# A change to a kernel

A Trainium2 kernel in raw Bass. Each change is traced through the code before it is run; then its result is given, and at the end why.

## The inputs

From the reference program:

~~~python
D_MODEL = 1024
BATCH = 1
SEQ = 1024
DEPTH = 2
CHUNK = 64
N_Q_HEADS = 8
N_KV_HEADS = 2
GROUP = N_Q_HEADS // N_KV_HEADS
HEAD_DIM = 64
WINDOW = 128
WINDOW_CHUNKS = WINDOW // CHUNK
ROPE_THETA = 500000.0
ROT_DIM = HEAD_DIM // 4
N_HG_HEADS = 4
HG_KEY_DIM = 128
HG_VAL_DIM = 128
D_FF = 2816
CONV_WIDTH = 3
EPS = 1e-6
MASK_VALUE = -1e30
MAX_POS_OFFSET = 8192
ATT_Q = N_Q_HEADS * HEAD_DIM
ATT_KV = N_KV_HEADS * HEAD_DIM
HG_K = N_HG_HEADS * HG_KEY_DIM
HG_V = N_HG_HEADS * HG_VAL_DIM
SPLIT_1 = ATT_Q
SPLIT_2 = SPLIT_1 + ATT_KV
SPLIT_3 = SPLIT_2 + ATT_KV
SPLIT_4 = SPLIT_3 + HG_K
SPLIT_5 = SPLIT_4 + HG_K
SPLIT_6 = SPLIT_5 + HG_V
SPLIT_7 = SPLIT_6 + HG_V
D_IN = SPLIT_7 + 2 * D_MODEL
kernel_name = "hybrid_swa_sink_hgrn2_convglu"
_drawn_inputs = setup_inputs
def setup_inputs(seed: int = 0) -> dict:
    key = jax.random.key(seed)
    ks = jax.random.split(key, 20)
    f32 = jnp.float32
    nrm = lambda k, shape, scale: jax.random.normal(k, shape, f32) * scale
    x = jax.random.normal(ks[0], (BATCH, SEQ, D_MODEL), f32)
    offset = jax.random.randint(ks[1], (BATCH, 1), 0, MAX_POS_OFFSET, dtype=jnp.int32)
    positions = offset + jnp.arange(SEQ, dtype=jnp.int32)[None, :]
    return {
        "x": x,
        "positions": positions,
        "norm1_g": 1.0 + nrm(ks[2], (DEPTH, D_MODEL), 0.02),
        "w_in": nrm(ks[3], (DEPTH, D_MODEL, D_IN), D_MODEL ** -0.5),
        "q_norm_g": 1.0 + nrm(ks[4], (DEPTH, HEAD_DIM), 0.02),
        "k_norm_g": 1.0 + nrm(ks[5], (DEPTH, HEAD_DIM), 0.02),
        "sinks": nrm(ks[6], (DEPTH, N_Q_HEADS), 1.0),
        "lb_logits": nrm(ks[7], (DEPTH, HG_K), 0.5),
        "hg_norm_g": 1.0 + nrm(ks[8], (DEPTH, HG_VAL_DIM), 0.02),
        "w_branch_a": nrm(ks[9], (DEPTH, ATT_Q, D_MODEL), ATT_Q ** -0.5),
        "w_branch_b": nrm(ks[10], (DEPTH, HG_V, D_MODEL), HG_V ** -0.5),
        "w_out": nrm(ks[11], (DEPTH, D_MODEL, D_MODEL), D_MODEL ** -0.5),
        "norm2_g": 1.0 + nrm(ks[12], (DEPTH, D_MODEL), 0.02),
        "w_up": nrm(ks[13], (DEPTH, D_MODEL, 2 * D_FF), D_MODEL ** -0.5),
        "conv_w": nrm(ks[14], (DEPTH, CONV_WIDTH, D_FF), CONV_WIDTH ** -0.5),
        "conv_b": nrm(ks[15], (DEPTH, D_FF), 0.01),
        "w_down": nrm(ks[16], (DEPTH, D_FF, D_MODEL), D_FF ** -0.5),
    }
def setup_inputs(seed=0):
    import zlib
    import numpy as np
    out = dict(_drawn_inputs(seed))
    spreads = {}
    factors = {'norm1_g': 3.647,
     'q_norm_g': 8.0,
     'k_norm_g': 8.0,
     'sinks': 8.0,
     'lb_logits': 3.405,
     'hg_norm_g': 6.074,
     'norm2_g': 2.807,
     'conv_b': 7.912}
    for name, (base, spread) in spreads.items():
        noise = np.random.default_rng([zlib.crc32(name.encode()), seed]).standard_normal(out[name].shape)
        drawn = base * np.exp(spread * noise) if base else spread * noise
        out[name] = __import__('jax').numpy.asarray(drawn.astype(out[name].dtype))
    for name, factor in factors.items():
        out[name] = (out[name] * factor).astype(out[name].dtype)
    return out
~~~

## The kernel

This version passes the check below. Parts that the changes do not touch are left out, as marked.

~~~python
import concourse.bass as bass
import concourse.mybir as mybir
import numpy as np
F32 = mybir.dt.float32
F32R = mybir.dt.float32r
I32 = mybir.dt.int32
U8 = mybir.dt.uint8
ALU = mybir.AluOpType
ACT = mybir.ActivationFunctionType
AX = mybir.AxisListType
ds = bass.ds
P = 128
SEQ, D, DEPTH = 1024, 1024, 2
CHUNK, HD, NQ, NKV = 64, 64, 8, 2
ROT = HD // 4
NH = 4
DFF = 2816
EPS = 1e-6
THETA = 500000.0
NEG = -1e30
HALF = SEQ // 2
NB = SEQ // P
KT = D // P
FT = DFF // P
PAIRS = NQ // 2
COL_K, COL_V = 512, 640
COL_HQ, COL_HF, COL_HI, COL_HG, COL_GA, COL_GB = 768, 1280, 1792, 2304, 2816, 3840
PG1, PG2, PHG, PLB, PQG, PKG, PCW, PCB = 0, 8, 16, 17, 21, 22, 23, 89
NROW = 111
POML, PSINK, NPAR = 111, 115, 123
C_ID, C_ONES, C_BLK, C_ROT, C_MASK, C_FREQ, C_LEV = 0, 128, 256, 384, 512, 896, 897
NCONST = C_LEV + 7 * P
LEVELS = (0, 32, 16, 8, 4, 2, 1)
W_QK, W_HEAD, W_MERGE, W_OUT, W_FFN, W_LAYER = 0, 6, 22, 46, 54, 120
O_HEAD, O_MERGE, O_OUT, O_FFN, O_LAYER = 6, 22, 54, 62, 194
B_PRO, B_NORM1, B_QK, B_HEAD, B_NORM2, B_LAYER = 18, 0, 2, 24, 128, 130
HG_USES = 12
HEAD_USES = 2 * HG_USES + 2
CONST_LOADS, PARAM_LOADS = 16 * 3, 16 * 11 * DEPTH
HIDDEN_GROUPS = FT // 2
MERGED = [(j, half) for half in range(2) for j in range(KT - 1)] + [(KT - 1, half) for half in range(2)]
TINY = 2.0 ** -63
# ... lines 43 to 71 left out
    def __init__(self, eng, sem, rnd, size):
        self.eng, self.sem, self.base, self.size, self.n = eng, sem, rnd * size, size, 0
    def __call__(self, ins):
        self.n += 1
        ins.then_inc(self.sem, 1)
        self.eng.wait_ge(self.sem, self.base + self.n)
    def end(self):
        assert self.n == self.size, (self.sem, self.n, self.size)
def apart(eng, sem):
    eng.wait_ge(sem, 1)
def taken_before(l, o, par):
    return 1 + l * O_LAYER + o - par
def taken(l, o, par, half):
    return taken_before(l, o, par) + half + 1
def used(l, w, n):
    return 8 * (l * W_LAYER + w) + n
def use(l, b):
    return B_PRO + l * B_LAYER + b
def qk_sum_use(i):
    return B_QK + 2 + 2 * max(2 * i - 1, 0)
def qk_rotate_use(i):
    return B_QK + 2 + 2 * min(2 * i + 2, 9)
def head_use(t):
    return B_HEAD + 2 + HEAD_USES * t
def token_major_use(t):
    return B_HEAD + HEAD_USES * t
def halves(t, c):
    return t.rearrange("p (b two c) -> p b two c", two=2, c=c)
def build(nc, A, out):
    R1 = 16512
    R2 = R1 + 32768
    R3 = R2 + 65536
    R4 = R3 + 65536
    def at(name, off, shape, dt=F32):
        return nc.alloc_sbuf_tensor_at(name, [P] + list(shape), dt, offset=off)
    XT = at("x_t", R1, [KT, SEQ])
    MG = at("merged", R1, [KT, SEQ])
    KF = at("k_feat", R1, [P + SEQ])
    VT = at("v_tok", R1 + 4608, [NB + 1, P])
    CUM = at("cum", R1 + 9216, [SEQ])
    QS = at("hg_q", R1 + 13312, [SEQ])
    KK = at("hg_k", R1 + 17408, [SEQ])
    IT = at("hg_i_tok", R1 + 21504, [NB, P])
    TMP = at("evac", R1 + 25600, [SEQ])
    STATE = at("state", R1 + 29696, [5, P])
    EL = at("exp_last", R1 + 32256, [SEQ // CHUNK])
    HH = at("h_hi", R2, [KT, SEQ], F32R)
    HL = at("h_lo", R2 + 32768, [KT, SEQ], F32R)
    XIN = at("x_in", R2, [NB, D])
    AH = at("a_hi", R3, [4, SEQ], F32R)
    AL = at("a_lo", R3 + 16384, [4, SEQ], F32R)
    GH = at("g_hi", R3 + 32768, [4, SEQ], F32R)
    GL = at("g_lo", R3 + 49152, [4, SEQ], F32R)
    QF = at("q_feat", R3, [4, SEQ])
    OF = at("o_feat", R3 + 32768, [4, SEQ])
    GATE = at("gate", R3 + 49152, [4, SEQ])
    QR = [at(f"qk_raw{i}", R3 + x, [SEQ]) for i, x in enumerate((32768, 45056))]
    SQ = [at(f"qk_sq{i}", R3 + x, [SEQ]) for i, x in enumerate((36864, 61440))]
    T2 = at("qk_rotated", R3 + 40960, [SEQ])
    QKR = at("qk_rs", R3 + 28672, [SEQ])
    ROPE = at("rope", R3 + 53248, [2, SEQ])
    NSQ = at("norm_sq", R3 + 32768, [4, HALF])
    NACC = at("norm_sum", R3 + 40960, [SEQ])
    NRS = at("norm_rs", R3 + 45056, [SEQ])
    NHF = at("norm_h", R3 + 49152, [2, HALF])
    ANG = [at(f"ang{i}", R3 + 4096 * i, [SEQ]) for i in range(5)]
    POSI = at("pos_i", R3 + 20480, [SEQ], I32)
    PROW = at("par_rows", R3 + 24576, [2, P])
    LEVF = at("level_f", R3 + 28672, [896])
    OUTB = at("out_rows", R3, [2, D])
    UH = at("u_hi", R3, [2, 2, SEQ], F32R)
    UL = at("u_lo", R3 + 16384, [2, 2, SEQ], F32R)
    CB = at("conv_in", R3 + 32768, [2, SEQ + 2])
    CO = at("conv_out", R3 + 41088, [2, SEQ])
    UF = at("u_f", R3 + 49280, [2, SEQ])
    r = R4
    def more(name, shape, size, dt=F32):
        nonlocal r
        r += size
        return at(name, r - size, shape, dt)
    RAW = more("w_raw", [2, SEQ], 8192)
    WH = more("w_hi", [2, SEQ], 8192, F32R)
    WL = more("w_lo", [2, SEQ], 8192, F32R)
    CONST = more("consts", [C_LEV], 3616)
    LEVM = more("level_masks", [7, P], 896, U8)
    PARA = more("par_all", [DEPTH, NPAR], 992)
    PAR = more("par", [NPAR], 512)
    SA = at("sig", r, [2, SEQ])
    E = more("decay", [3, HALF], 6144)
    ST = more("s_t", [4, P], 2048)
    QE = more("q_decayed", [HALF], 2048)
    KE = more("k_decayed", [HALF], 2048)
    QB = more("q_block", [P], 512)
    PR = more("probs", [2, 2 * P], 2048)
    PT = more("probs_t", [4, P], 2048)
    GA = [at(f"gates_{i}", x, [1, SEQ]) for i, x in enumerate((R1, R1 + 4096, R1 + 25600, r - 4096))]
    STAT = more("stats", [16], 64)
    SMALL = more("small", [32], 128)
    assert r <= 229344, r
    IDENT, ONES = CONST[:, C_ID:C_ID + P], CONST[:, C_ONES:C_ONES + P]
    FREQ = CONST[:, C_FREQ:C_FREQ + 1]
    BLK, ROTM = CONST[:, C_BLK:C_BLK + P], CONST[:, C_ROT:C_ROT + P]
    G = [nc.alloc_psum_tensor(f"gemm{i}", [P, 512], F32) for i in range(4)]
    SC = nc.alloc_psum_tensor("scores", [P, 512], F32)
    PX = nc.alloc_psum_tensor("probs_x", [P, 512], F32)
    SM = [nc.alloc_psum_tensor(f"small_ps{i}", [P, 512], F32) for i in range(2)]
    XS = nc.dram_tensor("x_spill", [P, KT, SEQ], F32, kind="Internal")
    RS = nc.dram_tensor("rope_spill", [P, 2, SEQ], F32, kind="Internal")
# ... lines 180 to 190 left out
    s_sr = sem("small_read")
# ... lines 192 to 209 left out
    s_qb = sem("q_block_ready")
    s_as = sem("att_scores")
# ... lines 212 to 231 left out
    s_osd = sem("hg_o_sd")
# ... lines 233 to 249 left out
    def _(sp):
# ... lines 251 to 267 left out
        for b in range(2):
            sp.dma_start(XIN[:, 4 * b:4 * b + 4, :], x_rows[:, 4 * b:4 * b + 4, :]).then_inc(s_xin[b], 16)
        def load(l, w, slot, parts, waited=False):
            assert len(parts) == 3
            if not waited:
                apart(sp, s_mg)
                sp.wait_ge(s_rawfree, l * W_LAYER + w + 1)
            for dst, src in parts:
                sp.dma_start(dst, src).then_inc(s_raw[slot], 16)
        def columns(l, w, slot, name, col):
            dst = RAW[:, slot, :].rearrange("p (k c) -> p k c", k=KT)
            src = A[name][l].rearrange("(k p) n -> p k n", p=P)
            load(l, w, slot, [(dst[:, a:b, :], src[:, a:b, ds(col, P)]) for a, b in ((0, 3), (3, 6), (6, 8))])
# ... lines 281 to 300 left out
            def branches(w, slot, j):
                dst = RAW[:, slot, :].rearrange("p (k c) -> p k c", k=KT)
                wa = A["w_branch_a"][l].rearrange("(g t p) n -> g p t n", g=2, t=PAIRS)
                wb = A["w_branch_b"][l].rearrange("(k p) n -> p k n", p=P)
                load(l, w, slot, [(dst[0:HD, 0:4, :], wa[0][:, :, ds(j * P, P)]),
                                  (dst[HD:P, 0:4, :], wa[1][:, :, ds(j * P, P)]),
                                  (dst[:, 4:8, :], wb[:, :, ds(j * P, P)])])
# ... lines 308 to 327 left out
            def up(g, w):
                for i in range(2):
                    columns(l, w + 2 * i, 0, "w_up", (2 * g + i) * P)
                    columns(l, w + 2 * i + 1, 1, "w_up", (2 * g + i) * P + DFF)
            def down(g, w):
                for h in range(2):
                    dst = RAW[:, h, :].rearrange("p (k n) -> p k n", k=2)
                    src = A["w_down"][l].rearrange("(k p) n -> p k n", p=P)
                    c = h * HALF
                    load(l, w + h, h, [(dst[:, 0:1, :], src[:, ds(2 * g, 1), c:c + HALF]),
                                    (dst[:, 1:2, 0:256], src[:, ds(2 * g + 1, 1), c:c + 256]),
                                    (dst[:, 1:2, 256:HALF], src[:, ds(2 * g + 1, 1), c + 256:c + HALF])])
# ... lines 340 to 348 left out
        for b in range(NB):
            sp.wait_ge(s_sr, use(DEPTH, 2 * b + 1) + 1)
            sp.dma_start(out_rows[b], OUTB[:, b % 2, :]).then_inc(s_out[b % 2], 16)
        for i in range(2):
# ... lines 353 to 358 left out
        def split(w, slot):
            pool.wait_ge(s_raw[slot], 24 * (w - slot) + 48)
            pool.tensor_tensor(WH[:, slot, :], RAW[:, slot, :], ONES[:, 0:1].to_broadcast([P, SEQ]),
                               ALU.mult).then_inc(s_whi, 1)
            pool.wait_ge(s_whi, w + 1)
            pool.tensor_tensor(WL[:, slot, :], RAW[:, slot, :], WH[:, slot, :].bitcast(F32),
                               ALU.subtract).then_inc(s_split, 1)
            pool.wait_ge(s_split, w + 1)
            pool.tensor_tensor(SMALL[:, 2:3], SMALL[:, 0:1], SMALL[:, 1:2], ALU.add).then_inc(s_rawfree, 1)
# ... lines 368 to 375 left out
    def _(pe):
        pe.wait_ge(s_const, CONST_LOADS)
        pe.wait_ge(s_params, PARAM_LOADS)
        for b in range(B_PRO):
            if b >= 2:
                pe.wait_ge(s_sr, b - 1)
            bank = SM[b % 2]
            if b < 2:
# ... lines 384 to 392 left out
        def small(l, b, par):
            pe.wait_ge(s_sr, use(l, b) - 1)
            return SM[par]
        def passes(slot, xh, xl, half, weights, dst, marks, part=None):
            steps = [(a, x, k) for k in range(len(weights))
                     for a, x in ((WH, xh), (WH, xl), (WL, xh))]
            total = len(steps)
            lo, hi = (0, total) if part is None else (part * total // 2, (part + 1) * total // 2)
            for n in range(lo, hi):
                a, x, k = steps[n]
                mm = pe.matmul(dst, a[:, slot, weights[k]], x(k, half), start=(n == 0),
                               stop=(n == total - 1))
                if (n + 1) * marks % total == 0:
                    mm.then_inc(s_gemm, 1)
        def moving(t):
            return lambda k, half: t[:, k, half * HALF:(half + 1) * HALF]
        whole = [slice(k * P, (k + 1) * P) for k in range(KT)]
        def tile(l, w, slot, o, par, half, part=None):
            if part in (None, 0) and half == 0:
                pe.wait_ge(s_split, l * W_LAYER + w + 1)
                pe.wait_ge(s_taken[par], taken_before(l, o, par))
            passes(slot, moving(HH), moving(HL), half, whole, G[2 * par + half][:, :], 4, part)
        def norm_sum(l, n, b):
            for half in range(2):
                pe.wait_ge(s_acc, (2 * l + n) * 14 + 7 * (half + 1))
                bank = small(l, b + half, half)
                pe.matmul(bank[:, :], ONES, NACC[:, half * HALF:(half + 1) * HALF],
                          start=True, stop=True).then_inc(s_sw, 1)
        def qk_sum(l, i):
            for half in range(2):
                bank = small(l, qk_sum_use(i) + half, half)
                pe.wait_ge(s_qkq, l * 10 + 2 * i + half + 1)
                pe.matmul(bank[:, :], BLK, SQ[i % 2][:, half * HALF:(half + 1) * HALF],
                          start=True, stop=True).then_inc(s_sw, 1)
        def qk_rotate(l, i):
            pe.wait_ge(s_qkn, l * 5 + i + 1)
            for half in range(2):
                bank = small(l, qk_rotate_use(i) + half, half)
                pe.matmul(bank[:, :], ROTM, QR[i % 2][:, half * HALF:(half + 1) * HALF],
                          start=True, stop=True).then_inc(s_sw, 1)
        def to_token_major(l, b, src):
            for half in range(2):
                bank = small(l, b + half, half)
                for i in range(4):
                    c = (4 * half + i) * P
                    mm = pe.transpose(bank[:, i * P:(i + 1) * P], src[:, c:c + P], IDENT)
                mm.then_inc(s_sw, 1)
        def att_scores(l, t, m):
            pe.wait_ge(s_qb, (4 * l + t) * 8 + m + 1)
            for h in range(2):
                rows = slice(h * HD, (h + 1) * HD)
                if h == 1:
                    pe.wait_ge(s_as, 2 * ((4 * l + t) * 8 + m) + 1)
                pe.matmul(SC[:, h * 192:(h + 1) * 192], QB[rows, :],
                          KF[rows, m * P + CHUNK:(m + 2) * P], start=True, stop=True).then_inc(s_as, 1)
        def att_transpose(l, t, m):
            pe.wait_ge(s_ap, (4 * l + t) * 8 + m + 1)
            for n in range(4):
                mm = pe.transpose(PX[:, n * P:(n + 1) * P], PR[:, n // 2, (n % 2) * P:(n % 2 + 1) * P],
                                  IDENT)
            mm.then_inc(s_at, 1)
        def att_values(l, t, m):
            pe.wait_ge(s_ac, (4 * l + t) * 8 + m + 1)
            for h in range(2):
                rows = slice(h * HD, (h + 1) * HD)
                for kb in range(2):
                    mm = pe.matmul(PX[rows, 0:P], VT[:, m + kb, rows], PT[:, 2 * h + kb, :],
                                   start=(kb == 0), stop=(kb == 1))
            mm.then_inc(s_ao, 1)
        def hg_step(l, t, step):
            half, s = step // 8, step % 8
            b = head_use(t) + HG_USES * half
            rnd = 4 * l + t
            tok = half * HALF
            def product(n, lhs, rhs):
                bank = small(l, b + n, n % 2)
                for i in range(4):
                    c = slice(i * P, (i + 1) * P)
                    mm = pe.matmul(bank[:, c], lhs[:, c], rhs[:, c], start=True, stop=True)
                mm.then_inc(s_sw, 1)
            if s == 0:
# ... lines 474 to 478 left out
            if s == 5:
                pe.wait_ge(s_ket, rnd * 2 + half + 1)
                bank = small(l, b + 7, 1)
                for i in range(4):
                    mm = pe.transpose(bank[:, i * P:(i + 1) * P], KE[:, i * P:(i + 1) * P], IDENT)
                mm.then_inc(s_sw, 1)
            if s == 6:
                pe.wait_ge(s_sr, use(l, token_major_use(t) + 1) + 1)
                pe.wait_ge(s_sr, use(l, b + 7) + 1)
                for q in range(2):
                    bank = small(l, b + 8 + q, q)
                    for n, i in enumerate((0, 2, 1, 3)):
# ... lines 491 to 493 left out
                        rows = slice((c % 2) * CHUNK, (c % 2 + 1) * CHUNK)
                        mm = pe.matmul(bank[:, i * P:(i + 1) * P], KE[rows, (c // 2) * P:(c // 2 + 1) * P],
                                       IT[rows, 4 * half + c // 2, :], start=True, stop=True)
                        if n == 1:
                            mm.then_inc(s_rows, 1)
                    mm.then_inc(s_sw, 1)
            if s == 7:
                pe.wait_ge(s_sr, use(l, b + 6) + 1)
                pe.wait_ge(s_qe, rnd * 2 + half + 1)
                bank = small(l, b + 10, 0)
                for c in range(8):
                    cols = slice(c * CHUNK, (c + 1) * CHUNK)
                    pe.matmul(bank[:, cols], IT[:, 4 * half + c // 2, :],
                              ST[:, c // 2, (c % 2) * CHUNK:(c % 2 + 1) * CHUNK], start=True, stop=False)
                    n = 8 * half + c
                    pe.wait_ge(s_state, rnd * 16 + n + 1)
                    mm = pe.matmul(bank[:, cols], STATE[:, n % 5, :], QE[:, cols], start=False, stop=True)
                    if c < 7:
                        mm.then_inc(s_stu, 1)
                mm.then_inc(s_sw, 1)
        def hg_norm_sum(l, t, half):
            pe.wait_ge(s_osq, (4 * l + t) * 2 + half + 1)
            bank = small(l, head_use(t) + HG_USES * half + 11, 1)
            pe.matmul(bank[:, :], ONES, QE[:, :], start=True, stop=True).then_inc(s_sw, 1)
        def head_round(l, t, fresh, behind):
            for u in range(16):
                i, half, part = u // 4, u // 2 % 2, u % 2
                tile(l, 4 * t + (W_HEAD + i), i % 2, 4 * t + (O_HEAD + i), i % 2, half, part)
                if fresh:
                    if not behind and u == 1:
                        qk_sum(l, 4)
                        qk_rotate(l, 3)
                    if not behind and u == 5:
                        qk_rotate(l, 4)
                    if u % 2 == 0:
                        att_scores(l, t, u // 2)
                    else:
                        att_transpose(l, t, u // 2)
                if behind:
                    if u == 8:
                        hg_norm_sum(l, t - 1, 0)
                    hg_step(l, t - 1, u)
                if fresh and u % 2 == 1:
                    att_values(l, t, u // 2)
            if behind:
                hg_norm_sum(l, t - 1, 1)
            if fresh:
                o = 4 * t + (O_HEAD + 1)
                pe.wait_ge(s_taken[1], taken(l, o, 1, 1))
                to_token_major(l, token_major_use(t), TMP)
        with pe.Fori(0, DEPTH) as l:
            norm_sum(l, 0, B_NORM1)
            for w in range(6):
                for half in range(2):
                    if w == 0:
                        pe.wait_ge(s_hlo, (2 * l) * 16 + 8 * (half + 1))
                    tile(l, w, w % 2, w, w % 2, half)
                    if w == 1 and half == 0:
                        pe.wait_ge(s_taken[0], taken(l, 0, 0, 1))
                        to_token_major(l, B_QK, TMP)
                    if w >= 2 and half == 0:
                        qk_sum(l, w - 2)
                    if w >= 3 and half == 0:
                        qk_rotate(l, w - 3)
            head_round(l, 0, True, False)
            with pe.Fori(1, NH) as t:
                head_round(l, t, True, True)
            head_round(l, NH, False, True)
            def branches(w, slot, o):
                pe.wait_ge(s_split, l * W_LAYER + w + 1)
                for i, (xh, xl) in enumerate(((AH, AL), (GH, GL))):
                    pe.wait_ge(s_taken[i], taken_before(l, o + i, i))
                    for half in range(2):
                        passes(slot, moving(xh), moving(xl), half, whole[4 * i:4 * i + 4],
                               G[2 * i + half][:, :], 2)
            pe.wait_ge(s_ad, 32 * l + 32)
            pe.wait_ge(s_hgd, 4 * l + 4)
            for j in range(2):
                branches(W_MERGE + 4 + j, j, O_MERGE + 4 + 2 * j)
            with pe.Fori(1, KT // 2) as jj:
                for h in range(2):
                    w, o = 6 * jj + (W_MERGE + 3 * h), 8 * jj + (O_MERGE + 4 * h)
                    for i in range(2):
                        for half in range(2):
                            tile(l, w + i, (3 * h + i) % 2, o + i, i, half)
                    branches(w + 2, (3 * h + 2) % 2, o + 2)
            with pe.Fori(0, KT // 2) as jj:
# ... lines 581 to 587 left out
            norm_sum(l, 1, B_NORM2)
            def up(w, o, wait_h=False):
                for i in range(4):
                    for half in range(2):
                        if wait_h and i == 0:
                            pe.wait_ge(s_hlo, (2 * l + 1) * 16 + 8 * (half + 1))
                        tile(l, w + i, i % 2, o + i, i % 2, half)
            def down(g, w, o, buf):
                pe.wait_ge(s_ulo, (l * HIDDEN_GROUPS + g + 1) * 2)
                for j in range(KT):
                    slot, par = j // 4, j % 2
                    if j % 4 == 0:
                        pe.wait_ge(s_split, l * W_LAYER + w + slot + 1)
                    pe.wait_ge(s_taken[par], taken_before(l, o + j, par))
                    cols = [slice(k * HALF + (j % 4) * P, k * HALF + (j % 4 + 1) * P) for k in range(2)]
                    for half in range(2):
                        passes(slot, moving(UH[:, buf]), moving(UL[:, buf]), half, cols,
                               G[2 * par + half][:, :], 1)
# ... lines 606 to 622 left out
    def _(act):
# ... lines 624 to 629 left out
        act.wait_ge(s_lbx, 1)
        f(SMALL[:, 8:16], SMALL[:, 8:16], ACT.Exp).then_inc(s_lbx, 1)
        def cols(half):
            return slice(half * HALF, (half + 1) * HALF)
        def evac(l, w, o, par, half, dst, func=ACT.Copy, n=None, **kw):
            act.wait_ge(s_gemm, used(l, w, 4 * (half + 1) if n is None else n))
            f(dst, G[2 * par + half][:, :], func, **kw).then_inc(s_taken[par], 1)
        def rsqrt(x, done, n, dst=None):
            dst = x if dst is None else dst
            f(dst, x, ACT.Ln).then_inc(done, 1)
            act.wait_ge(done, 2 * n + 1)
            f(dst, dst, ACT.Exp, scale=-0.5).then_inc(done, 1)
        def norm(l, n):
            r0 = 2 * l + n
            for half in range(2):
                for j in range(KT):
                    i = half * KT + j
                    if half == 0:
                        if n == 0:
                            act.wait_ge(s_x, l * KT + j + 1)
                        else:
                            act.wait_ge(s_taken[j % 2], taken(l, O_OUT + j, j % 2, 1))
                    if j >= 4 or half == 1:
                        k = i - 4
                        act.wait_ge(s_acc, r0 * 14 + 7 * (k // KT) + max(k % KT, 1))
                    f(NSQ[:, i % 4, :], XT[:, j, cols(half)], ACT.Square).then_inc(s_sq, 1)
            for half in range(2):
                act.wait_ge(s_sr, use(l, (B_NORM1, B_NORM2)[n] + half) + 1)
                rsqrt(NRS[:, cols(half)], s_sd, r0 * 2 + half)
            for i in range(2 * KT):
                act.wait_ge(s_h, r0 * 16 + i + 1)
                f(HH[:, i % KT, cols(i // KT)], NHF[:, i % 2, :], ACT.Copy).then_inc(s_hhi, 1)
        def qk_rsqrt(l, i):
            for half in range(2):
                act.wait_ge(s_sr, use(l, qk_sum_use(i) + half) + 1)
                rsqrt(SQ[i % 2][:, cols(half)], s_qks, l * 10 + 2 * i + half, QKR[:, cols(half)])
        def q_block(l, t, m):
            f(QB[:, :], QF[:, ds(t * 1, 1), m * P:(m + 1) * P] if not isinstance(t, int)
              else QF[:, t:t + 1, m * P:(m + 1) * P], ACT.Copy).then_inc(s_qb, 1)
        def att_exp(l, t, m):
            act.wait_ge(s_am, (4 * l + t) * 8 + m + 1)
            for h in range(2):
                f(PR[:, h, CHUNK:], PR[:, h, CHUNK:], ACT.Exp, bias=STAT[:, 4 + h:5 + h],
                  scale=HD ** -0.5, accum_out=STAT[:, 8 + h:9 + h])
            f(STAT[:, 10:12], STAT[:, 6:8], ACT.Exp).then_inc(s_ae, 1)
        def hg_exp(l, t, half, n):
            rnd = (4 * l + t) * 2 + half
            sub = (0, 1, 2, 3, 4, 5, 5, 6)[n]
            act.wait_ge(s_sub, rnd * 7 + sub + 1)
            if n == 6:
                f(QE[:, :], CUM[:, cols(half)], ACT.Exp).then_inc(s_exp, 1)
            else:
                x = KE[:, :] if n == 5 else E[:, (n if n < 5 else 5) % 3, :]
                f(x, x, ACT.Exp).then_inc(s_exp, 1)
        def hg_step(l, t, step):
            half, s = step // 8, step % 8
            for n in {0: (2,), 1: (3,), 2: (4, 5, 6), 3: (7,)}.get(s, ()):
                hg_exp(l, t, half, n)
            if half == 0 and s in (6, 7):
                hg_exp(l, t, 1, s - 6)
            if s == 7:
                act.wait_ge(s_sr, use(l, head_use(t) + HG_USES * half + 10) + 1)
                f(QE[:, :], (OF[:, ds(t, 1), cols(half)]), ACT.Square).then_inc(s_osq, 1)
        def hg_norm(l, t, half):
            act.wait_ge(s_sr, use(l, head_use(t) + HG_USES * half + 11) + 1)
            rsqrt(KE[:, :], s_osd, (4 * l + t) * 2 + half)
        def head_round(l, t, fresh, behind):
            if fresh:
                q_block(l, t, 0)
            for u in range(16):
                if not fresh and u in (5, 9, 13):
                    i = u // 4 - 1
                    for half in range(2):
                        evac(l, W_MERGE + i, O_MERGE + i, i % 2, half, GA[i][:, 0, cols(half)], ACT.Sigmoid)
                if fresh and u in (5, 9):
                    i = u // 4 - 1
                    w, o = 4 * t + (W_HEAD + i), 4 * t + (O_HEAD + i)
                    for half in range(2):
                        if i == 0:
                            evac(l, w, o, 0, half, GATE[:, ds(t, 1), cols(half)], ACT.Silu)
                        else:
                            evac(l, w, o, 1, half, TMP[:, cols(half)])
                if fresh and u % 2 == 0:
                    att_exp(l, t, u // 2)
                    if u < 14:
                        q_block(l, t, u // 2 + 1)
                    if not behind and u == 2:
                        qk_rsqrt(l, 4)
                if behind:
                    if u == 8:
                        hg_norm(l, t - 1, 0)
                    hg_step(l, t - 1, u)
            if behind and not fresh:
                for half in range(2):
                    evac(l, W_MERGE + 3, O_MERGE + 3, 1, half, GA[3][:, 0, cols(half)], ACT.Sigmoid)
                hg_norm(l, t - 1, 1)
            if fresh:
                w, o = 4 * t + (W_HEAD + 2), 4 * t + (O_HEAD + 2)
                for half in range(2):
                    evac(l, w, o, 0, half, QS[:, cols(half)], ACT.Silu)
                for half in range(2):
                    act.wait_ge(s_gemm, used(l, w + 1, 4 * (half + 1)))
                    f(KK[:, cols(half)], G[2 + half][:, :], ACT.Sigmoid, scale=-1.0)
                    f(CUM[:, cols(half)], G[2 + half][:, :], ACT.Sigmoid).then_inc(s_taken[1], 1)
                if behind:
                    hg_norm(l, t - 1, 1)
                act.wait_ge(s_clamp, 4 * l + t + 1)
                f(CUM[:, :], CUM[:, :], ACT.Ln, bias=LBCUR[:, 0:1], scale=LBCUR[:, 1:2]).then_inc(s_ln, 1)
                act.wait_ge(s_cum, 4 * l + t + 1)
                f(EL[:, :], CUM[:, CHUNK - 1::CHUNK], ACT.Exp).then_inc(s_el, 1)
                for n in range(2):
                    hg_exp(l, t, 0, n)
        LBCUR = STAT[:, 14:16]
        with act.Fori(0, DEPTH) as l:
            norm(l, 0)
            act.wait_ge(s_sp, 32 * l + 32)
            for half in range(2):
                evac(l, 0, 0, 0, half, TMP[:, cols(half)])
            for i in range(5):
                w = i + 1
                if i >= 2:
                    act.wait_ge(s_qkd, 5 * l + i - 1)
                for half in range(2):
                    act.wait_ge(s_gemm, used(l, w, 4 * (half + 1)))
                    f(SQ[i % 2][:, cols(half)], G[2 * (w % 2) + half][:, :], ACT.Square).then_inc(s_qkq, 1)
                    f(QR[i % 2][:, cols(half)], G[2 * (w % 2) + half][:, :], ACT.Copy).then_inc(s_taken[w % 2], 1)
                if i < 4:
                    qk_rsqrt(l, i)
            act.wait_ge(s_qkd, 5 * l + 2)
            head_round(l, 0, True, False)
            with act.Fori(1, NH) as t:
                head_round(l, t, True, True)
            head_round(l, NH, False, True)
            with act.Fori(1, KT // 2) as jj:
                for h in range(2):
                    w, o = 6 * jj + (W_MERGE + 3 * h), 8 * jj + (O_MERGE + 4 * h)
                    act.wait_ge(s_mg, 8 * l + 2 * jj + (h + 1))
                    for i in range(2):
                        for half in range(2):
                            evac(l, w + i, o + i, i, half, SA[:, i, cols(half)], ACT.Sigmoid)
            for j, half in MERGED:
                if half == 0:
                    act.wait_ge(s_mg, 8 * l + j + 2)
                f(HH[:, j, cols(half)], MG[:, j, cols(half)], ACT.Copy).then_inc(s_mh, 1)
            norm(l, 1)
            def up(g, w, o, buf):
                n = (l * HIDDEN_GROUPS + g) * 2
                for i in range(2):
                    for half in range(2):
                        evac(l, w + 2 * i, o + 2 * i, 0, half, CB[:, i, 2 + half * HALF:2 + (half + 1) * HALF])
                    act.wait_ge(s_co, n + i + 1)
                    f(CO[:, i, :], CO[:, i, :], ACT.Silu).then_inc(s_si, 1)
                    act.wait_ge(s_taken[1], taken(l, o + 2 * i + 1, 1, 1))
                    f(UH[:, buf, i, :], UF[:, i, :], ACT.Copy).then_inc(s_uhi, 1)
            up(0, W_FFN, O_FFN, 0)
            with act.Fori(0, HIDDEN_GROUPS // 2) as p:
                w, o = 12 * p + (W_FFN + 4), 24 * p + (O_FFN + 4)
                up(2 * p + 1, w, o, 1)
                up(2 * p + 2, w + 6, o + 12, 0)
    @block.vector
    def _(dve):
        tt, ts_, stt, copy = dve.tensor_tensor, dve.tensor_scalar, dve.scalar_tensor_tensor, dve.tensor_copy
        def cols(half):
            return slice(half * HALF, (half + 1) * HALF)
        def over(ap, shape):
            return ap.to_broadcast(shape)
# ... lines 796 to 803 left out
        for _ in range(4):
# ... lines 805 to 811 left out
        for i, quarter in enumerate((0.25, 0.0)):
# ... lines 813 to 820 left out
            init(ts_(red[:, :], red[:, :], quarter * 2 * np.pi, 3.1415925, ALU.add, ALU.min))
            ts_(red[:, :], red[:, :], -3.1415925, None, ALU.max).then_inc(s_ang, 1)
        for b in range(2):
            dve.wait_ge(s_sw, b + 1)
            copy(PARA[:, b, 0:NROW], SM[b][:, 0:NROW]).then_inc(s_sr, 1)
        assert DEPTH == 2
        lbs = [PARA[:, l, PLB:PLB + NH] for l in range(DEPTH)]
        dve.wait_ge(s_sr, 2)
        init(tt(SMALL[:, 4:8], lbs[0], lbs[1], ALU.max))
        for l in range(DEPTH):
# ... lines 831 to 844 left out
        for b in range(2, B_PRO):
            j, half = (b - 2) % KT, (b - 2) // KT
            dve.wait_ge(s_sw, b + 1)
            copy(XT[:, j, cols(half)], SM[b % 2][:, :]).then_inc(s_sr, 1)
            if half == 1:
                dve.wait_ge(s_sr, b + 1)
                dve.memset(SMALL[:, 31:32], 0.0).then_inc(s_x, 1)
        init.end()
        def written(l, b):
            dve.wait_ge(s_sw, use(l, b) + 1)
        def norm(l, n, b, gain):
            r0 = 2 * l + n
# ... lines 857 to 866 left out
            for half in range(2):
                written(l, b + half)
                rs = NRS[:, cols(half)]
                ts_(rs, SM[half][:, :], 1.0 / D, EPS, ALU.mult, ALU.add).then_inc(s_sr, 1)
            for half in range(2):
                rs = NRS[:, cols(half)]
# ... lines 873 to 884 left out
        def qk_variance(l, i):
            var = SQ[i % 2]
            for half in range(2):
                written(l, qk_sum_use(i) + half)
                ts_(var[:, cols(half)], SM[half][:, :], 1.0 / HD, EPS, ALU.mult, ALU.add).then_inc(s_sr, 1)
        def qk_norm(l, i):
            st = Steps(dve, d_qk, 5 * l + i, 3)
            gain = PAR[:, PKG:PKG + 1] if i == 0 else PAR[:, PQG:PQG + 1]
            raw, var = QR[i % 2], SQ[i % 2]
            dve.wait_ge(s_qks, 2 * (10 * l + 2 * i + 2))
            rs = QKR[:, :]
            st(stt(var[:, :], var[:, :], -0.5, rs, ALU.mult, ALU.mult))
            st(tt(var[:, :], var[:, :], rs, ALU.mult))
            st(stt(var[:, :], var[:, :], 1.5, rs, ALU.add, ALU.mult))
            dve.wait_ge(s_taken[(i + 1) % 2], taken(l, i + 1, (i + 1) % 2, 1))
            stt(raw[:, :], raw[:, :], gain, var[:, :], ALU.mult, ALU.mult).then_inc(s_qkn, 1)
        def qk_rope(l, i):
            st = Steps(dve, d_rope, 5 * l + i, 1)
            raw = QR[i % 2]
            b = qk_rotate_use(i)
            for half in range(2):
                written(l, b + half)
                tt(T2[:, cols(half)], SM[half][:, :], ROPE[:, 1, cols(half)], ALU.mult).then_inc(s_sr, 1)
            dve.wait_ge(s_sr, use(l, b + 2))
            st(tt(raw[:, :], raw[:, :], ROPE[:, 0, :], ALU.mult))
            dst = KF[:, P:] if i == 0 else QF[:, i - 1, :]
            tt(dst, raw[:, :], T2[:, :], ALU.add).then_inc(s_qkd, 1)
        def att_shift(l, t, m):
# ... lines 913 to 922 left out
            st(tt(STAT[:, 6:8], sink, STAT[:, 2:4], ALU.subtract))
            ts_(STAT[:, 4:6], STAT[:, 2:4], -1.0, None, ALU.mult).then_inc(s_am, 1)
            return st
        def att_probs(l, t, m, st):
            a = (4 * l + t) * 8 + m
            dve.wait_ge(s_ae, a + 1)
            st(tt(STAT[:, 8:10], STAT[:, 8:10], STAT[:, 10:12], ALU.add))
            st(dve.reciprocal(STAT[:, 12:14], STAT[:, 8:10]))
            tt(PR[:, :, CHUNK:], PR[:, :, CHUNK:],
               STAT[:, 12:14].rearrange("p (h o) -> p h o", o=1).to_broadcast([P, 2, 192]),
               ALU.mult).then_inc(s_ap, 1)
            st.end()
            dve.wait_ge(s_at, a + 1)
            copy(PT[:, :, :], PX[:, :].rearrange("p (n c) -> p n c", n=4)).then_inc(s_ac, 1)
        def att_split(l, t, m):
            a = (4 * l + t) * 8 + m
            dve.wait_ge(s_ao, a + 1)
            blk = slice(m * P, (m + 1) * P)
            st = Steps(dve, d_split, a, 1)
            st(ts_(AH[:, ds(t, 1), blk], PX[:, 0:P].rearrange("p (o c) -> p o c", o=1), 1.0, None, ALU.mult))
            tt(AL[:, ds(t, 1), blk], PX[:, 0:P].rearrange("p (o c) -> p o c", o=1),
               AH[:, ds(t, 1), blk].bitcast(F32), ALU.subtract).then_inc(s_ad, 1)
        def exponent(l, t, half, n):
            c = LEVELS[n + 1]
            cum, e = halves(CUM[:, cols(half)], c), halves(E[:, n % 3, :], c)
            meet = cum[:, :, 0, c - 1:c].to_broadcast([P, HALF // (2 * c), c])
            tt(e[:, :, 0, :], meet, cum[:, :, 0, :], ALU.subtract)
            tt(e[:, :, 1, :], cum[:, :, 1, :], meet, ALU.subtract).then_inc(s_sub, 1)
        def factor(l, t, half, n):
            rnd = (4 * l + t) * 2 + half
            c = LEVELS[n + 1]
            dve.wait_ge(s_exp, rnd * 8 + (n if n < 5 else 7) + 1)
            e = halves(E[:, n % 3, :], c)
            for two, x in enumerate((KK, QS)):
                ins = tt(e[:, :, two, :], e[:, :, two, :], halves(x[:, cols(half)], c)[:, :, two, :], ALU.mult)
            ins.then_inc(s_fac, 1)
        def states(l, t, half, lo, hi):
            rnd = 4 * l + t
            for m in range(lo, hi + 1):
# ... lines 962 to 971 left out
                if last:
                    if n < 16:
                        dve.wait_ge(s_state, rnd * 16 + n + 1)
                    else:
                        dve.wait_ge(s_state, rnd * 16 + n)
                    dve.memset(SMALL[:, 31:32], 0.0).then_inc(s_sr, 1)
        def hg_step(l, t, step):
            half, s = step // 8, step % 8
# ... lines 980 to 992 left out
            if s == 3:
                exponent(l, t, half, 5)
                dve.wait_ge(s_exp, (rnd * 2 + half) * 8 + 7)
                tt(KE[:, :], KE[:, :], KK[:, cols(half)], ALU.mult).then_inc(s_ket, 1)
                tt(QE[:, :], QE[:, :], QS[:, cols(half)], ALU.mult).then_inc(s_qe, 1)
            if s == 6 and half == 0:
# ... lines 999 to 1002 left out
            if s == 0:
                written(l, b)
                tt(ST[:, :, :], bank3(0), mask(0), ALU.mult).then_inc(s_sr, 1)
            if s < 6:
                written(l, b + s + 1)
                dve.wait_ge(s_sr, use(l, b + s) + 1)
                dve.memset(SMALL[:, 31:32], 0.0)
                dve.copy_predicated(ST[:, :, :], mask(s + 1), bank3((s + 1) % 2)).then_inc(s_sr, 1)
            if s == 5:
                written(l, b + 7)
                copy(KE[:, :], SM[1][:, :]).then_inc(s_sr, 1)
            if s == 6:
                written(l, b + 8)
# ... lines 1016 to 1018 left out
            if s == 7:
                written(l, b + 9)
                states(l, t, half, 5, 8)
                written(l, b + 10)
                ts_(OF[:, ds(t, 1), cols(half)], SM[0][:, :].rearrange("p (o c) -> p o c", o=1),
                    1.0, None, ALU.mult).then_inc(s_sr, 1)
        def hg_variance(l, t, half):
            written(l, head_use(t) + HG_USES * half + 11)
            ts_(KE[:, :], SM[1][:, :], 1.0 / P, EPS, ALU.mult, ALU.add).then_inc(s_sr, 1)
        def hg_norm(l, t, half):
            rnd = (4 * l + t) * 2 + half
            st = Steps(dve, d_hgn, rnd, SIZES["hgn"])
            dve.wait_ge(s_osd, 2 * rnd + 2)
            r3 = lambda x: x.rearrange("p (o c) -> p o c", o=1)
            ke = r3(KE[:, :])
            st(stt(ke, ke, PAR[:, PHG:PHG + 1], OF[:, ds(t, 1), cols(half)], ALU.mult, ALU.mult))
            st(tt(ke, ke, GATE[:, ds(t, 1), cols(half)], ALU.mult))
            st(ts_(GH[:, ds(t, 1), cols(half)], ke, 1.0, None, ALU.mult))
            ins = tt(GL[:, ds(t, 1), cols(half)], ke, GH[:, ds(t, 1), cols(half)].bitcast(F32), ALU.subtract)
            if half == 1:
                ins.then_inc(s_hgd, 1)
            st.end()
        def prepare(l, t, behind):
            rnd = 4 * l + t
            o = 4 * t + (O_HEAD + 3)
            st = Steps(dve, d_prep, rnd, SIZES["prep"])
            st(ts_(STAT[:, 14:15], PAR[:, ds(t + PLB, 1)], 1.0, None, ALU.mult))
            st(ts_(STAT[:, 15:16], PAR[:, ds(t + POML, 1)], 1.0, None, ALU.mult))
            st(dve.memset(STATE[:, 0, :], 0.0))
            dve.memset(SMALL[:, 31:32], 0.0).then_inc(s_state, 1)
            dve.wait_ge(s_taken[1], taken(l, o, 1, 1))
            ts_(CUM[:, :], CUM[:, :], TINY, None, ALU.max).then_inc(s_clamp, 1)
            st(ts_(KK[:, :], KK[:, :], STAT[:, 15:16], None, ALU.mult))
            b = token_major_use(t)
            for half in range(2):
                written(l, b + half)
                copy(IT[:, 4 * half:4 * half + 4, :],
                     SM[half][:, :].rearrange("p (n c) -> p n c", n=4)).then_inc(s_sr, 1)
            if behind:
                hg_norm(l, t - 1, 1)
            dve.wait_ge(s_ln, rnd + 1)
            for n in range(SEQ // CHUNK):
                c = CUM[:, n * CHUNK:(n + 1) * CHUNK]
                ins = dve.tensor_tensor_scan(c, ONES[:, 0:CHUNK], c, 0.0, ALU.mult, ALU.add)
            st(ins)
            dve.memset(SMALL[:, 31:32], 0.0).then_inc(s_cum, 1)
            exponent(l, t, 0, 0)
            exponent(l, t, 0, 1)
            factor(l, t, 0, 0)
            st.end()
        SINKT = SMALL[:, 24:26]
        def head_round(l, t, fresh, behind):
            if fresh:
                st = Steps(dve, d_sink, 4 * l + t, 1)
                st(ts_(SINKT, PAR[:, ds(t + PSINK, 2, step=PAIRS)], 1.0, None, ALU.mult))
            for u in range(16):
                if not behind and u == 1:
                    qk_variance(l, 4)
                    qk_rope(l, 3)
                if not behind and u == 6:
                    qk_rope(l, 4)
                if fresh:
                    if u % 2 == 0:
                        att = att_shift(l, t, u // 2)
                    else:
                        att_probs(l, t, u // 2, att)
                if not behind and u == 2:
                    qk_norm(l, 4)
                if behind:
                    if u == 8:
                        hg_variance(l, t - 1, 0)
                    if u == 9:
                        hg_norm(l, t - 1, 0)
                    hg_step(l, t - 1, u)
                if fresh and u % 2 == 1:
                    att_split(l, t, u // 2)
            if behind:
                hg_variance(l, t - 1, 1)
            if fresh:
                prepare(l, t, behind)
            else:
                hg_norm(l, t - 1, 1)
        with dve.Fori(0, DEPTH) as l:
            st = Steps(dve, d_par, l, 1)
            st(ts_(PAR[:, :], PARA[:, ds(l, 1), :].rearrange("p o n -> p (o n)"), 1.0, None, ALU.mult))
            norm(l, 0, B_NORM1, PG1)
            dve.wait_ge(s_sp, 32 * l + 32)
# ... lines 1106 to 1108 left out
            for half in range(2):
                written(l, B_QK + half)
                ins = copy(VT[:, 1 + 4 * half:5 + 4 * half, :],
                           SM[half][:, :].rearrange("p (n c) -> p n c", n=4))
                ins.then_inc(s_sr, 1)
            dve.wait_ge(s_rl, 16 * l + 16)
            qk_variance(l, 0)
# ... lines 1116 to 1124 left out
            def merge(j, w, o, o_gates, gates):
                for i in range(2):
                    dve.wait_ge(s_taken[i], taken(l, o_gates + i, i, 1))
                    for half in range(2):
                        dve.wait_ge(s_gemm, used(l, w, 4 * i + 2 * (half + 1)))
                        g = gates[i][:, 0, cols(half)]
                        tt(g, g, G[2 * i + half][:, :], ALU.mult).then_inc(s_taken[i], 1)
                dve.wait_ge(s_taken[0], taken(l, o, 0, 1))
                dve.wait_ge(s_taken[1], taken(l, o + 1, 1, 1))
                tt(MG[:, ds(j, 1), :], gates[0][:, :, :], gates[1][:, :, :], ALU.add).then_inc(s_mg, 1)
            def merged_low(n):
                j, half = MERGED[n]
                dve.wait_ge(s_mh, l * 2 * KT + n + 1)
                tt(HL[:, j, cols(half)], MG[:, j, cols(half)], HH[:, j, cols(half)].bitcast(F32),
                   ALU.subtract).then_inc(s_ml, 1)
# ... lines 1140 to 1166 left out
            def up(g, w, o, buf):
# ... lines 1168 to 1184 left out
                st.end()
            def down(w, o, done=False):
                for j in range(KT):
                    par = j % 2
                    for half in range(2):
                        dve.wait_ge(s_gemm, used(l, w + j // 4, 2 * (j % 4) + half + 1))
                        x = XT[:, j, cols(half)]
                        tt(x, x, G[2 * par + half][:, :], ALU.add).then_inc(s_taken[par], 1)
                    if done:
                        dve.wait_ge(s_taken[par], taken(l, o + j, par, 1))
                        dve.memset(SMALL[:, 31:32], 0.0).then_inc(s_x, 1)
# ... lines 1196 to 1203 left out
        for b in range(2 * NB):
            written(DEPTH, b)
            if b % 2 == 0 and b >= 4:
                dve.wait_ge(s_out[b // 2 % 2], 16 * (b // 4))
            copy(OUTB[:, (b // 2) % 2, cols(b % 2)], SM[b % 2][:, :]).then_inc(s_sr, 1)
    block.__exit__(None, None, None)
SIZES = {"init": 33, "att": 6, "hgn": 3, "prep": 5}
_INS = ["x", "positions", "norm1_g", "w_in", "q_norm_g", "k_norm_g", "sinks", "lb_logits", "hg_norm_g",
        "w_branch_a", "w_branch_b", "w_out", "norm2_g", "w_up", "conv_w", "conv_b", "w_down"]
def kernel(**inputs):
# ... lines 1214 to 1217 left out
    for name in _INS + ["consts"]:
        a = constants() if name == "consts" else np.ascontiguousarray(inputs[name])
        arrays[f"in_{name}"] = a
        args[name] = nc.dram_tensor(f"in_{name}", a.shape, mybir.dt.from_np(a.dtype), kind="ExternalInput").ap()
    out = nc.dram_tensor("out_x", (1, SEQ, D), F32, kind="ExternalOutput").ap()
# ... lines 1223 to 1226 left out
~~~

## The check

Each version is built for the chip and then run in the instruction-level simulator with its race detector on. The run must end, and the outputs must be finite and agree with the reference within bounds. A version can fail by a data race, a semaphore race, a deadlock, NaN or inf, wrong values, a read of memory that it has not written, or a refusal by the build. The simulator fills memory that was never written with NaN and refuses most reads of bytes that still belong to an earlier tile.

## Change 1, to the kernel above

~~~diff
--- before.py
+++ after.py
@@ -123,6 +123,7 @@
     GH = at("g_hi", R3 + 32768, [4, SEQ], F32R)
     GL = at("g_lo", R3 + 49152, [4, SEQ], F32R)
     QF = at("q_feat", R3, [4, SEQ])
+    QF5 = at("q_feat_5", R3, [5, SEQ])
     OF = at("o_feat", R3 + 32768, [4, SEQ])
     GATE = at("gate", R3 + 49152, [4, SEQ])
     QR = [at(f"qk_raw{i}", R3 + x, [SEQ]) for i, x in enumerate((32768, 45056))]
@@ -438,7 +439,7 @@
                     mm = pe.transpose(bank[:, i * P:(i + 1) * P], src[:, c:c + P], IDENT)
                 mm.then_inc(s_sw, 1)
         def att_scores(l, t, m):
-            pe.wait_ge(s_qb, (4 * l + t) * 8 + m + 1)
+            pe.wait_ge(s_qb, 33 * l + 8 * t + (m + 1))
             for h in range(2):
                 rows = slice(h * HD, (h + 1) * HD)
                 if h == 1:
@@ -516,18 +517,21 @@
             bank = small(l, head_use(t) + HG_USES * half + 11, 1)
             pe.matmul(bank[:, :], ONES, QE[:, :], start=True, stop=True).then_inc(s_sw, 1)
         def head_round(l, t, fresh, behind):
+            quarter = 0
             for u in range(16):
-                i, half, part = u // 4, u // 2 % 2, u % 2
-                tile(l, 4 * t + (W_HEAD + i), i % 2, 4 * t + (O_HEAD + i), i % 2, half, part)
+                if fresh and u % 2 == 0:
+                    att_scores(l, t, u // 2)
+                for _ in range(4 if u == 0 else 0 if u in (7, 14, 15) else 1):
+                    i, half, part = quarter // 4, quarter // 2 % 2, quarter % 2
+                    tile(l, 4 * t + (W_HEAD + i), i % 2, 4 * t + (O_HEAD + i), i % 2, half, part)
+                    quarter += 1
                 if fresh:
                     if not behind and u == 1:
                         qk_sum(l, 4)
                         qk_rotate(l, 3)
                     if not behind and u == 5:
                         qk_rotate(l, 4)
-                    if u % 2 == 0:
-                        att_scores(l, t, u // 2)
-                    else:
+                    if u % 2 == 1:
                         att_transpose(l, t, u // 2)
                 if behind:
                     if u == 8:
@@ -664,8 +668,7 @@
                 act.wait_ge(s_sr, use(l, qk_sum_use(i) + half) + 1)
                 rsqrt(SQ[i % 2][:, cols(half)], s_qks, l * 10 + 2 * i + half, QKR[:, cols(half)])
         def q_block(l, t, m):
-            f(QB[:, :], QF[:, ds(t * 1, 1), m * P:(m + 1) * P] if not isinstance(t, int)
-              else QF[:, t:t + 1, m * P:(m + 1) * P], ACT.Copy).then_inc(s_qb, 1)
+            f(QB[:, :], QF5[:, ds(t, 1), m * P:(m + 1) * P], ACT.Copy).then_inc(s_qb, 1)
         def att_exp(l, t, m):
             act.wait_ge(s_am, (4 * l + t) * 8 + m + 1)
             for h in range(2):
@@ -690,11 +693,16 @@
             if s == 7:
                 act.wait_ge(s_sr, use(l, head_use(t) + HG_USES * half + 10) + 1)
                 f(QE[:, :], (OF[:, ds(t, 1), cols(half)]), ACT.Square).then_inc(s_osq, 1)
-        def hg_norm(l, t, half):
-            act.wait_ge(s_sr, use(l, head_use(t) + HG_USES * half + 11) + 1)
-            rsqrt(KE[:, :], s_osd, (4 * l + t) * 2 + half)
+        def hg_norm(l, t, half, part=None):
+            n = (4 * l + t) * 2 + half
+            if part in (None, 0):
+                act.wait_ge(s_sr, use(l, head_use(t) + HG_USES * half + 11) + 1)
+                f(KE[:, :], KE[:, :], ACT.Ln).then_inc(s_osd, 1)
+            if part in (None, 1):
+                act.wait_ge(s_osd, 2 * n + 1)
+                f(KE[:, :], KE[:, :], ACT.Exp, scale=-0.5).then_inc(s_osd, 1)
         def head_round(l, t, fresh, behind):
-            if fresh:
+            if fresh and not behind:
                 q_block(l, t, 0)
             for u in range(16):
                 if not fresh and u in (5, 9, 13):
@@ -713,6 +721,8 @@
                     att_exp(l, t, u // 2)
                     if u < 14:
                         q_block(l, t, u // 2 + 1)
+                    else:
+                        q_block(l, t + 1, 0)
                     if not behind and u == 2:
                         qk_rsqrt(l, 4)
                 if behind:
@@ -732,9 +742,11 @@
                     f(KK[:, cols(half)], G[2 + half][:, :], ACT.Sigmoid, scale=-1.0)
                     f(CUM[:, cols(half)], G[2 + half][:, :], ACT.Sigmoid).then_inc(s_taken[1], 1)
                 if behind:
-                    hg_norm(l, t - 1, 1)
+                    hg_norm(l, t - 1, 1, 0)
                 act.wait_ge(s_clamp, 4 * l + t + 1)
                 f(CUM[:, :], CUM[:, :], ACT.Ln, bias=LBCUR[:, 0:1], scale=LBCUR[:, 1:2]).then_inc(s_ln, 1)
+                if behind:
+                    hg_norm(l, t - 1, 1, 1)
                 act.wait_ge(s_cum, 4 * l + t + 1)
                 f(EL[:, :], CUM[:, CHUNK - 1::CHUNK], ACT.Exp).then_inc(s_el, 1)
                 for n in range(2):
@@ -1054,8 +1066,6 @@
                 written(l, b + half)
                 copy(IT[:, 4 * half:4 * half + 4, :],
                      SM[half][:, :].rearrange("p (n c) -> p n c", n=4)).then_inc(s_sr, 1)
-            if behind:
-                hg_norm(l, t - 1, 1)
             dve.wait_ge(s_ln, rnd + 1)
             for n in range(SEQ // CHUNK):
                 c = CUM[:, n * CHUNK:(n + 1) * CHUNK]
@@ -1065,6 +1075,8 @@
             exponent(l, t, 0, 0)
             exponent(l, t, 0, 1)
             factor(l, t, 0, 0)
+            if behind:
+                hg_norm(l, t - 1, 1)
             st.end()
         SINKT = SMALL[:, 24:26]
         def head_round(l, t, fresh, behind):
~~~

### Trace

1. Diff in order.
 - `QF5`: a five-row F32 name at R3, 20480 bytes. Its row 4 is at R3+16384, which is `AL` row 0.
 - `att_scores` waits on `s_qb` at `33 * l + 8 * t + (m + 1)`.
 - PE `head_round`: scores come before the tiles, and quarters are dealt 4 at u=0, 0 at u=7, 14, 15, and 1 elsewhere.
 - ACT `q_block` reads `QF5[:, ds(t, 1), ...]`.
 - ACT `hg_norm` splits into Ln and Exp on `KE`, counted by `s_osd`.
 - ACT `head_round`: block 0 is copied up front only in round 0; every fresh round copies `q_block(l, t + 1, 0)` at u=14.
 - The `CUM` Ln now sits between the two `KE` steps.
 - DVE `prepare`: `hg_norm(l, t - 1, 1)` moves behind `factor(l, t, 0, 0)`.

2. `s_qb` counts. Round 0 of a layer gives 1 + 7 + 1 = 9 increments, and rounds 1, 2, 3 give 8 each, so 33 per layer.
 - l=0, t=0, m=0 waits 1; m=7 waits 8; t=1, m=0 waits 9, which is the ninth increment.
 - t=3, m=7 waits 32, and the junk copy makes 33.
 - l=1, t=0, m=0 waits 34, the first real copy of that layer; its t=3, m=7 waits 65 out of 66.
 All increments come from ACT, a strict FIFO engine, so each value names one copy. The counts agree.

3. Operands of the new copy. With t in 1..3, `ds(t + 1, 1)` reaches row 4 of a five-row tensor: in bounds. With t=0 it is row 1. `ds` with a plain integer already occurs at `AH[:, ds(t, 1), blk]` for t=0. The source keeps the `[P, 1, 128]` shape of both old forms. `QF5` claims no space beyond R3's 65536 bytes.

4. Who writes `QF5` rows before they are read? Row t+1 is `QF` row t+1, written by `qk_rope(l, t + 2)`. Row 1 needs `s_qkd` at 5l+3, and ACT waited for `5 * l + i - 1` with i=4, exactly that. Rows 2 and 3 come from `qk_rope` 3 and 4, on DVE at u=1 and u=6 of round 0; ACT reads them in rounds 1 and 2 after `s_am` waits whose increments are later on the in-order DVE queue. Does `att_split` spoil them? It writes `AH` row t in round t, while the copy reads row t+1.

5. Row 4, read in round 3, is bytes R3+16384 to R3+16896, or `AL[:, 0, 0:128]`. `att_split(l, 0, 0)` wrote them in round 0, and DVE signalled `s_am` for m=1 afterwards. They are initialised and finite. Round 3 writes only `AL` row 3. The next writer there is `UL` in the FFN, which needs ACT's later `s_uhi`. The copied junk lands in `QB` and is replaced by `q_block(l + 1, 0, 0)` before count 34. Harmless.

6. `QB` and `SC` reuse. Copy (t+1, 0) follows `att_exp(l, t, 7)`, which waits for `s_am` of m=7. That shift's body is partly left out, but its printed tail derives from the maxima of the scores, so score m=7 has finished with `QB`, and the `SC` handoff has the same form as for m to m+1 inside a round. Bank `SC` is thus rewritten by PE only behind that chain.

7. Quarter count: u=0 issues 0-3; u=1..6 issue 4-9; u=8..13 issue 10-15. All sixteen occur, in the old order, so starts, stops and `s_gemm` marks are unchanged. Only the places of the waits move.

8. Can PE stop for ever at an earlier tile?
 - Quarter 4 at u=1 needs `s_taken[1]` from the KK/CUM evacuation closing the previous ACT round. Of PE that needs only work already issued; for t=0 it is the w=5 copy to `QR`, before ACT's head round.
 - Quarter 8 at u=5 needs `s_taken[0]` from ACT's u=5 evacuation. ACT gets there after `att_exp(l, t, 2)`, whose scores PE issued at u=4, and after hg steps up to 4, also issued. The evacuation needs quarters 0-3.
 - Quarter 12 at u=10 needs ACT's u=9 evacuation: quarters 4-7, `hg_norm(l, t-1, 0)`, and so PE's `hg_norm_sum` of u=8, all issued.
 - Round 4 evacuates at u=5, 9, 13: quarters 8-11 are issued by u=9, so u=13 is met.
 Weight splits depend on gemm completion and loads; part of that pool code is left out, but the weight order is the same.

9. Scores ahead of tiles: at even u, copy m=u/2 is made at ACT u-2. For u=12 it lies behind ACT's u=9 evacuation, needing quarters 4-7, issued by u=4. For u=8 it lies behind the u=5 one. For u=0 of t=0, ACT waits `s_qkd` 5l+2 and earlier 5l+3, whose `qk_rotate(l, 2)` PE issued at w=5. In round 0, `qk_sum(l, 4)` and `qk_rotate(l, 3)` stay at u=1, before `qk_variance` and ACT's u=2 rsqrt. No cycle appears.

10. Earlier gemms and evacuation targets. `TMP` at ACT u=9 is written behind the gemm of quarter 7, which PE issues after the prior round's `to_token_major`. `GA[1]`, over `VT`, and `GA[3]`, over `PR` and `PT`, wait for round 4 gemms that follow `att_values(l, 3, 7)` on PE; matmuls complete in program order by the Trainium skill's tensor engine page. `QS`, `KK` and `CUM` are written after ACT's u=15 wait on use b+10, behind DVE's last reads.

11. Split rsqrt. For n=(4l+t-1)*2+1, Ln brings `s_osd` to 2n+1, the `CUM` Ln intervenes, then Exp waits 2n+1 and brings 2n+2. The `CUM` Ln touches `CUM` and `STAT[:, 14:16]`, not `KE`. Half 0 and round 4 use part `None`, both steps. DVE waits `2 * rnd + 2`, matching.

12. Moved DVE `hg_norm`. ACT: Exp on `KE`, then `s_cum`, `EL`, then E exponentials. DVE: `s_ln`, scans, `s_cum`, two exponents, `factor` waits `s_exp`, then `s_osd`. Each wait is met by an earlier opposite step. Between variance and the norm, does anything write `KE`? Those steps use `CUM`, `E[0]`, `E[1]`, `KK`, `QS`; `hg_exp` n=5, the one on `KE`, comes in the next round behind a DVE `s_sub`. `GH` and `GL` row t-1 overlie `OF` and `GATE` row t-1; the next ACT `GATE` write is row t+1. `prep` still counts 5 and `hgn` 3, on separate semaphores. `s_hgd` still reaches 4l+4 before the merge.

13. Weighing. The riskiest new access is the row 4 read through `QF5`; `att_split(l, 0, 0)` supplies its bytes and the `33 * l` wait skips its result. The next risk, quarter 8 at u=5, closes on ACT's `if fresh and u in (5, 9)` and its round 4 twin. Nothing printed fails, so the forecast is a pass, with small doubt from left-out pool and shift lines.

Verdict before the run: it passes the check (chance of passing: 88 in 100).

### Result

The version read memory that it had not written, or went out of bounds.

~~~text
RuntimeError: Attempt to read data for sbuf tensor q_feat_5_68 (id: 25) accessed memory that's potentially conflicting with
  - q_feat_67 (line 106, 
~~~

## Trying a fix

The message refuses a read through `q_feat_5` (id 25) because its bytes may conflict with `q_feat`; line 106 is the shared `return nc.alloc_sbuf_tensor_at` in `at`, and the list is cut there. `qk_rope` writes `QF`, while the changed `q_block` reads the same bytes as `QF5`, a second tensor that nothing writes. Even copy (0, 0) is such a read, so `QF5` and its use set the fault off. Round 3's row 4 is the same slip: `AL` wrote those bytes, so a five-row `QF` would not cure it. The repair here reads `QF` under its own name, rows 0 to 3 only. Peeling ACT's round 3 lets Python omit its extra copy while earlier prefetches stay. Copies per layer become 8 + 1 + 8 + 8 + 7 = 32, so the wait needs `(4 * l + t) * 8` again.

~~~diff
--- before.py
+++ after.py
@@ -124,5 +124,4 @@
     GL = at("g_lo", R3 + 49152, [4, SEQ], F32R)
     QF = at("q_feat", R3, [4, SEQ])
-    QF5 = at("q_feat_5", R3, [5, SEQ])
     OF = at("o_feat", R3 + 32768, [4, SEQ])
     GATE = at("gate", R3 + 49152, [4, SEQ])
@@ -440,5 +439,5 @@
                 mm.then_inc(s_sw, 1)
         def att_scores(l, t, m):
-            pe.wait_ge(s_qb, 33 * l + 8 * t + (m + 1))
+            pe.wait_ge(s_qb, (4 * l + t) * 8 + m + 1)
             for h in range(2):
                 rows = slice(h * HD, (h + 1) * HD)
@@ -669,5 +668,5 @@
                 rsqrt(SQ[i % 2][:, cols(half)], s_qks, l * 10 + 2 * i + half, QKR[:, cols(half)])
         def q_block(l, t, m):
-            f(QB[:, :], QF5[:, ds(t, 1), m * P:(m + 1) * P], ACT.Copy).then_inc(s_qb, 1)
+            f(QB[:, :], QF[:, ds(t, 1), m * P:(m + 1) * P], ACT.Copy).then_inc(s_qb, 1)
         def att_exp(l, t, m):
             act.wait_ge(s_am, (4 * l + t) * 8 + m + 1)
@@ -722,5 +721,5 @@
                     if u < 14:
                         q_block(l, t, u // 2 + 1)
-                    else:
+                    elif not isinstance(t, int) or t + 1 < NH:
                         q_block(l, t + 1, 0)
                     if not behind and u == 2:
@@ -770,6 +769,7 @@
             act.wait_ge(s_qkd, 5 * l + 2)
             head_round(l, 0, True, False)
-            with act.Fori(1, NH) as t:
+            with act.Fori(1, NH - 1) as t:
                 head_round(l, t, True, True)
+            head_round(l, NH - 1, True, True)
             head_round(l, NH, False, True)
             with act.Fori(1, KT // 2) as jj:
~~~

Every query read now uses the name that `qk_rope` wrote, and the prefetch stops at row 3. Layer counts run 1 to 32, then 33 is the next layer's first real copy, matching the restored wait. The peeled round issues the same ACT waits and increments, with integer `t` as in rounds 0 and 4. Remaining risks are a larger ACT program and a race in the reordered norm or quarters that the early stop hid; the traced handoffs argue against one. Chance of passing: 86 in 100.

The patched version passed the check.

The run confirms that reading `QF` itself in rows 0 to 3 removes the refused read; the patched version was not run on a chip. The patch removes the read that the checker refuses and gives up only round 3's unused look-ahead copy. It only quiets the check: both versions copy the same bytes for every block of queries that a score uses. The name, the dropped copy and the count were tested together, so none is proven alone. The forecast's "same ACT waits and increments" is off by one: the peeled round makes 7 `s_qb` increments, not 8.

## Why change 1 failed

The deciding rule comes from the check's text: most reads, `q_block`'s activation among them, are refused where their bytes still belong to another tensor, whatever values they hold. Before the change, `q_block` read `QF`, the name that `qk_rope` wrote, and took only row t, before `att_split` overwrote each block as `AH`.

Only the checker objects: the SBUF page of the Trainium skill gives an operand as a start address with steps, so both names reach the same bytes. The printed waits order them, and no score uses the row 4 copy: in layer 0 the next layer's first copy replaces it, and after layer 1 no score follows.

The trace in hindsight. Step 4 went wrong. It asked who writes the `QF5` rows and answered "Row t+1 is `QF` row t+1", treating equal addresses as enough. Step 5 repeated this for row 4: "They are initialised and finite", though they were written as `AL`. Neither held the read against the stated refusal of bytes that belong to another tile, and neither looked at row 0, which the first copy reads. Listing the printed writes under the name `QF5` would have shown none at all.

Step 13 ranked the row 4 read as the main risk, which was near, but closed it on byte contents. The counts of steps 2 and 7 stand on recount, and the patched version keeps the quarters of step 7 and passes.

To carry over. When a change adds a second fixed-address name over a live SBUF tensor and reads through it, look for a write under that same name before the first read, with none under another name in between; for most reads, correct bytes and ordering do not satisfy this checker.
